# A change to a kernel

A Trainium2 kernel in raw Bass. Each change is traced through the code before it is run; then its result is given, and at the end why.

## The inputs

From the reference program:

~~~python
D_MODEL = 2048
BATCH = 1
SEQ = 512
DEPTH = 1
MIX_WIDTH = D_MODEL
GLA_HEADS = 4
GLA_DV = MIX_WIDTH // 2 // GLA_HEADS
GLA_DK = GLA_DV // 2
GLA_RANK = 16
GLA_TAU = 16.0
GLA_CHUNK = 64
ATT_HEADS = 16
ATT_HD = (MIX_WIDTH - GLA_HEADS * GLA_DV) // ATT_HEADS
DILATED_PATTERNS = ((128, 1), (512, 4), (2048, 16))
PEER_NKEYS = 128
PEER_EXPERTS = PEER_NKEYS * PEER_NKEYS
PEER_HEADS = 8
PEER_TOPK = 16
PEER_DQ = 256
PEER_TOKEN_BLOCK = 64
EPS = 1e-6
NEG = -1e30
GLA_QK = GLA_HEADS * GLA_DK
GLA_V = GLA_HEADS * GLA_DV
ATT_W = ATT_HEADS * ATT_HD
IN_SPLITS = (GLA_QK, GLA_QK, GLA_V, GLA_V, GLA_RANK, GLA_RANK, ATT_W, ATT_W, ATT_W)
IN_WIDTH = sum(IN_SPLITS)
kernel_name = "hymba_gla_dilated_peer_encoder"
_drawn_inputs = setup_inputs
def setup_inputs(seed: int = 0) -> dict:
    key = jax.random.key(seed)
    ks = jax.random.split(key, 20)
    nrm = lambda k, shape, scale: jax.random.normal(k, shape, jnp.float32) * scale
    L = DEPTH
    return {
        "x": nrm(ks[0], (BATCH, SEQ, D_MODEL), 1.0),
        "norm1_g": 1.0 + nrm(ks[1], (L, D_MODEL), 0.02),
        "w_in": nrm(ks[2], (L, D_MODEL, IN_WIDTH), D_MODEL ** -0.5),
        "gla_gate_up_f": nrm(ks[3], (L, GLA_RANK, GLA_QK), GLA_RANK ** -0.5),
        "gla_gate_bias_f": nrm(ks[4], (L, GLA_QK), 0.1),
        "gla_gate_up_b": nrm(ks[5], (L, GLA_RANK, GLA_QK), GLA_RANK ** -0.5),
        "gla_gate_bias_b": nrm(ks[6], (L, GLA_QK), 0.1),
        "gla_norm_g": 1.0 + nrm(ks[7], (L, GLA_DV), 0.02),
        "att_norm_g": 1.0 + nrm(ks[8], (L, ATT_W), 0.02),
        "w_out": nrm(ks[9], (L, MIX_WIDTH, D_MODEL), MIX_WIDTH ** -0.5),
        "norm2_g": 1.0 + nrm(ks[10], (L, D_MODEL), 0.02),
        "peer_w_q": nrm(ks[11], (L, D_MODEL, PEER_HEADS * PEER_DQ), D_MODEL ** -0.5),
        "peer_sub_keys": nrm(ks[12], (L, PEER_HEADS, 2, PEER_NKEYS, PEER_DQ // 2), (PEER_DQ // 2) ** -0.5),
        "peer_u": nrm(ks[13], (L, PEER_EXPERTS, D_MODEL), D_MODEL ** -0.5),
        "peer_v": nrm(ks[14], (L, PEER_EXPERTS, D_MODEL), 0.5),
        "final_norm_g": 1.0 + nrm(ks[15], (D_MODEL,), 0.02),
    }
def setup_inputs(seed=0):
    import zlib
    import numpy as np
    out = dict(_drawn_inputs(seed))
    spreads = {}
    factors = {}
    for name, (base, spread) in spreads.items():
        noise = np.random.default_rng([zlib.crc32(name.encode()), seed]).standard_normal(out[name].shape)
        drawn = base * np.exp(spread * noise) if base else spread * noise
        out[name] = __import__('jax').numpy.asarray(drawn.astype(out[name].dtype))
    for name, factor in factors.items():
        out[name] = (out[name] * factor).astype(out[name].dtype)
    return out
~~~

## The kernel

This version passes the check below. Parts that the changes do not touch are left out, as marked.

~~~python
from collections import namedtuple
from contextlib import ExitStack
import concourse.bass as bass
import numpy as np
from concourse import mybir
F32 = mybir.dt.float32
U8 = mybir.dt.uint8
F32R = mybir.dt.float32r
U32 = mybir.dt.uint32
ALU = mybir.AluOpType
ACT = mybir.ActivationFunctionType
AX = mybir.AxisListType
P = 128
T = 512
TT = T // P
D = 2048
KD = D // P
GLA_HEADS, DK, DV, RANK, CHUNK = 4, 128, 256, 16, 64
NC = T // CHUNK
DVT = DV // P
ATT_HEADS, HD = 16, 64
NKEYS, PEER_HEADS, TOPK = 128, 8, 16
# ... lines 23 to 27 left out
JOB_GATE = 0
GROUP = 6
NGLA = GLA_HEADS
# ... lines 31 to 41 stand in the diff
NVEC = V_SLOPE + ATT_HEADS
VEC_TOP = 52
BANKS_FREE, HOT_FREE = 4, 2
KV_BANKS = (2, 3, 4, 7)
VEC_GLA, VEC_ATT = 8, 34
U1 = 16
U2 = 16
TB = T // U2
VG = 4
# ... lines 51 to 54 left out
def job(first, per, i, j):
    slot = (first + j) % 2
    return Job(first + per * i + j, slot, (first + j - slot) // 2 + (per // 2) * i)
class Chain:
    def __init__(self, eng, sem):
        self.eng, self.sem, self.n, self.base = eng, sem, 0, 0
    def __call__(self, ins):
        self.n += 1
        ins.then_inc(self.sem, 1)
        self.eng.wait_ge(self.sem, self.base + self.n)
# ... lines 65 to 70 left out
def layer(nc, x_t, weights, peer_v, sub_keys, vectors, gate_up, dist, count, ident, scan_mask, steps, out_t,
          stop_after=None):
    with ExitStack() as ctx:
        def sb(name, shape, dt=F32):
            return ctx.enter_context(nc.sbuf_tensor(name, shape, dt))
        def sem(name):
            return ctx.enter_context(nc.semaphore(name))
        psum = ctx.enter_context(nc.psum_tensor("psum", [P, 8, T], F32))
        act_hi, act_lo = sb("act_hi", [P, KD, T], F32R), sb("act_lo", [P, KD, T], F32R)
        raw = sb("raw", [P, 2, KD, P])
        w_hi, w_lo = sb("w_hi", [P, 2, KD, P], F32R), sb("w_lo", [P, 2, KD, P], F32R)
        cur = sb("cur", [P, KD, T])
        work = sb("work", [P, 28, T])
# ... lines 84 to 88 left out
        gate_dram = nc.dram_tensor("gate_dram", [U2, P, NKEYS * TB], F32, kind="Internal").ap()
        s_raw = [sem("s_raw0"), sem("s_raw1")]
        s_hi, s_lo = sem("s_hi"), sem("s_lo")
        s_jobmm, s_jobev = sem("s_jobmm"), sem("s_jobev")
        s_const, s_ones, s_mask, s_dbg = sem("s_const"), sem("s_ones"), sem("s_mask"), sem("s_dbg")
        s_x = [sem(f"s_x{q}") for q in range(4)]
        s_sq, s_add, s_ssmm, s_rinv, s_r = sem("s_sq"), sem("s_add"), sem("s_ssmm"), sem("s_rinv"), sem("s_r")
        s_n, s_nhi, s_nlo = sem("s_n"), sem("s_nhi"), sem("s_nlo")
        s_vec, s_act = sem("s_vec"), sem("s_act")
        s_take = sem("s_take")
        s_up, s_z, s_zb, s_ln, s_cum, s_exc, s_e, s_dec = [sem(n) for n in (
            "s_up", "s_z", "s_zb", "s_ln", "s_cum", "s_exc", "s_e", "s_dec")]
        s_qk, s_vtp, s_vt, s_att, s_ate, s_atm, s_ats, s_ktp, s_kt = [sem(n) for n in (
            "s_qk", "s_vtp", "s_vt", "s_att", "s_ate", "s_atm", "s_ats", "s_ktp", "s_kt")]
        s_kv, s_st, s_o, s_osq, s_oss, s_ginv, s_gr, s_sil, s_y = [sem(n) for n in (
            "s_kv", "s_st", "s_o", "s_osq", "s_oss", "s_ginv", "s_gr", "s_sil", "s_y")]
# ... lines 105 to 110 stand in the diff
        s_tke, s_tkx, s_route, s_rtp, s_rt = sem("s_tke"), sem("s_tkx"), sem("s_route"), sem("s_rtp"), sem("s_rt")
        s_gst, s_gd = [sem(f"s_gst{n}") for n in range(4)], [sem(f"s_gd{n}") for n in range(2)]
        s_hot, s_gmm, s_gev = sem("s_hot"), sem("s_gmm"), sem("s_gev")
        s_v, s_a, s_g = [sem(f"s_v{n}") for n in range(VG)], [sem(f"s_a{n}") for n in range(VG)], [sem("s_g0"), sem("s_g1")]
        s_vh, s_vl, s_w, s_wh, s_wl, s_vmm = [sem(n) for n in ("s_vh", "s_vl", "s_w", "s_wh", "s_wl", "s_vmm")]
        s_hl, s_vend, s_vev, s_fin, s_out = sem("s_hl"), sem("s_vend"), sem("s_vev"), sem("s_fin"), sem("s_out")
        block = ctx.enter_context(nc.Block())
        up, gates_in = sb("up", [32 + RANK, DK]), sb("gates_in", [P, T])
        gd, gup = gates_in[0:32 + RANK], gates_in[64:96 + RANK]
# ... lines 120 to 128 stand in the diff
        vt = work[:, 25:27].rearrange("p a (b e) -> p (a b) e", e=DV)
        at = work[:, 27].rearrange("p (d a c) -> p d a c", d=2, c=CHUNK)
        at_sum = sb("at_sum", [P, NC // 2, P])
        osq, sil, g_r, g_ri = work[:, 19:21], work[:, 12:14], work[:, 14], work[:, 15]
        state = cur[:, 8:16]
        logit, prob, prob_t = work[:, 12:14], work[:, 14:16], work[:, 16:18]
        dist_t = work[:, 18:22]
        count_t = work[:, 22].bitcast(U8).rearrange("p (b t) -> p b t", t=T)
        va = work[:, 24:27].rearrange("p a b -> p (a b)")[:, 0:16 * (HD + 1)].rearrange(
# ... lines 138 to 143 stand in the diff
        tk_in, tk_cut = [work[:, 4, 256 * n:256 * n + 256].rearrange("p (c k) -> p c k", c=2) for n in range(2)]
        pair_sum, pair_cut = work[:, 5, 0:256], work[:, 5, 256:512]
        picked, chosen = [work[:, 6, 256 * n:256 * n + 256].rearrange("p (a b) -> p a b", b=TOPK) for n in range(2)]
        tiny = work[:, 7].rearrange("p (n k) -> p n k", k=TOPK)
# ... lines 148 to 161 stand in the diff
        g_hi, g_lo = [x[:, :, :, :].rearrange("p s k c -> p (s k c)").rearrange("p (n t) -> p n t", t=T) for x in (w_hi, w_lo)]
        @block.sync
        def _(sp):
            for n in range(2):
                sp.dma_start(raw[:, n], weights[n].rearrange("p (k c) -> p k c", c=P)).then_inc(s_raw[n], 16)
            last = JOB_Q + 1 if stop_after == "mix" else NJOBS
            with sp.Fori(0, (last - 3) // 2) as i:
                for j in range(2):
                    J = job(2, 2, i, j)
                    sp.wait_ge(s_lo, J.n - 1)
                    sp.dma_start(raw[:, J.slot], weights[bass.ds(J.n, 1)].rearrange("o p (k c) -> p (o k) c", c=P)
                                 ).then_inc(s_raw[J.slot], 16)
            for n in range(2 + 2 * ((last - 3) // 2), last):
                sp.wait_ge(s_lo, n - 1)
                sp.dma_start(raw[:, n % 2], weights[n].rearrange("p (k c) -> p k c", c=P)).then_inc(s_raw[n % 2], 16)
            if stop_after == "mix":
                return
            def v_tile(half, i, r, e, early):
                n = NKEYS * half + 8 * i + 4 * r + e
                if not early:
                    sp.wait_ge(s_vl, n - 3)
                rows = bass.ds(8 * i + 4 * r + e, 1)
                sp.dma_start(v_raw[:, e], peer_v.rearrange("(m p) d -> m p d", p=P)[rows, :, HALF * half:HALF * (half + 1)]
                             .rearrange("o p d -> p (o d)")).then_inc(s_v[e], 16)
            def w_tiles(half, i, r, first):
                n = NKEYS * half + 8 * i + 4 * r
# ... lines 188 to 194 stand in the diff
                if not first:
                    sp.wait_ge(s_w, n - 3)
                sp.dma_start(a_t[:, e], gelu_dram[bass.ds(8 * i + 4 * r + e, 1)].rearrange("o p t -> p (o t)")
                             ).then_inc(s_a[e], 16)
# ... lines 199 to 217 stand in the diff
                        sp.dma_start(cur[:, 8 * k:8 * k + 8], h_dram[:, 8 * k:8 * k + 8]).then_inc(s_hl, 16)
                with sp.Fori(1 - half, VR // 2) as i:
                    v_round(i)
        @block.gpsimd
        def _(pool):
            for q in range(4):
                pool.dma_start(cur[:, 4 * q:4 * q + 4], x_t[:, 4 * q:4 * q + 4]).then_inc(s_x[q], 16)
# ... lines 225 to 236 left out
                            out=a, in_=a, compare_op=ALU.is_ge, fill=0.0, base=0,
                            pattern=[[0, NC // 2], [1 - 2 * d, CHUNK]], channel_multiplier=2 * d - 1,
                        ).then_inc(s_atm, 1)
# ... lines 240 to 251 stand in the diff
            pool.wait_ge(s_jobev, JOB_Q)
            for q in range(4):
                pool.dma_start(h_dram[:, 4 * q:4 * q + 4], cur[:, 4 * q:4 * q + 4]).then_inc(s_hsaved, 16)
            pool.wait_ge(s_hsaved, 64)
            if stop_after == "mix":
                pool.dma_start(out_t.rearrange("(k p) t -> p k t", p=P), cur[:, :]).then_inc(s_dbg, 16)
                pool.wait_ge(s_dbg, 16)
                return
            pool.wait_ge(s_nlo, 3 * KD)
            pool.dma_start(count_up, steps).then_inc(s_keys, 16)
            def store_gelu(i, j):
                pool.wait_ge(s_jobev, 4 * i + (JOB_U + j + 1))
                pool.dma_start(gelu_dram[bass.ds(4 * i + j, 1)].rearrange("o p t -> p (o t)"), gelu_t[:, j]).then_inc(s_gst[j], 16)
            with pool.Fori(0, U1) as i:
                for j in range(4):
                    store_gelu(i, j)
            with pool.Fori(0, U2 // 2) as i:
                for r in range(2):
                    for j in range(4):
                        store_gelu(2 * i + (U1 + r), j)
                    pool.wait_ge(s_gev, 16 * i + 8 * r + 8 + BANKS_FREE)
                    pool.dma_start(gate_dram[bass.ds(2 * i + r, 1)].rearrange("o p c -> p (o c)"),
                                   gate_t[:, r].rearrange("p i t -> p (i t)")).then_inc(s_gd[r], 16)
# ... lines 275 to 280 left out
        def _(act):
            link = Chain(act, s_act)
            act.sem_inc(s_gev, BANKS_FREE)
            def split(J, first=False):
                act.wait_ge(s_raw[J.slot], 16 * (J.use + 1))
                if not first:
                    act.wait_ge(s_jobmm, J.n - 1)
                nc.scalar.copy(w_hi[:, J.slot], raw[:, J.slot]).then_inc(s_hi, 1)
# ... lines 289 to 291 left out
            def square(stage, k, slot, src):
                if not (isinstance(k, int) and k < SQ_BASE[stage] + 2):
                    act.wait_ge(s_add, k - 1)
                nc.scalar.activation(sq_tmp[stage][:, slot], src, ACT.Square).then_inc(s_sq, 1)
# ... lines 296 to 298 left out
            def halves(k, src, made):
                if made:
                    act.wait_ge(s_n, made)
                nc.scalar.copy(act_hi[:, k], src).then_inc(s_nhi, 1)
# ... lines 303 to 311 left out
            for j in range(GROUP):
                J = job(JOB_GROUPS, 0, 0, j)
# ... lines 314 to 324 left out
            with act.Fori(0, NGLA) as h:
# ... lines 326 to 346 left out
                def scores(d):
                    act.wait_ge(s_att, 2 * h + d + 1)
                    nc.scalar.copy(at[:, d].rearrange("p a c -> p (a c)"), psum[:, 4, 256 * d:256 * d + 256]).then_inc(s_ate, 1)
                    act.wait_ge(s_ktp, 2 * h + d + 1)
                    nc.scalar.copy(kt[:, d], psum[:, 2 + d]).then_inc(s_kt, 1)
# ... lines 352 to 362 left out
                for p in range(PARTS):
                    next_jobs(p, JOB_GROUPS + GROUP, h, h + 1)
                    if p in at_part:
# ... lines 366 to 375 stand in the diff
                            act.wait_ge(s_ptp, 16 * g + p - 1)
                        nc.scalar.activation(prob[:, p % 2], logit[:, p % 2], ACT.Exp,
                                             bias=negmax[:, p % 2:p % 2 + 1]).then_inc(s_p, 1)
                    if not jobs:
                        if p == 0:
                            act.wait_ge(s_take, NGLA + NATT)
                            act.wait_ge(s_ot, 2 * NATT - 2)
# ... lines 383 to 391 stand in the diff
            with act.Fori(0, NATT - 1) as g:
                attention(g, first, g, True)
# ... lines 394 to 407 stand in the diff
            if stop_after == "mix":
                return
            act.wait_ge(s_hsaved, 64)
            with act.Fori(0, PEER_HEADS) as i:
                for j in range(2):
# ... lines 413 to 415 left out
                    nc.scalar.copy(cur[:, :].rearrange("p (a q) t -> p a (q t)", a=TT)[:, :, bass.ds(2 * P * i + P * j, P)],
                                   psum[:, 2 + j].rearrange("p (a k) -> p a k", k=NKEYS)).then_inc(s_sc, 1)
            def gelu(J, j, stores):
                act.wait_ge(s_jobmm, J.n + 1)
                if stores is not None:
                    act.wait_ge(s_gst[j], 16 * stores)
                nc.scalar.activation(gelu_t[:, j], psum[:, J.slot], ACT.Gelu).then_inc(s_jobev, 1)
# ... lines 423 to 454 left out
            def v_highs(half, i, r, e, early=False):
# ... lines 456 to 459 left out
                nc.scalar.copy(v_hi[:, e], v_raw[:, e]).then_inc(s_vh, 1)
                act.wait_ge(s_w, n + 1)
                nc.scalar.copy(g_hi[:, e], weight_t[:, e % 2]).then_inc(s_wh, 1)
            for half in range(2):
# ... lines 464 to 470 left out
                with act.Fori(1, VR // 2) as i:
                    for r in range(2):
                        for e in range(VG):
                            v_highs(half, i, r, e)
            for m in range(HT, KD):
                act.wait_ge(s_vev, m + 1)
                square(3, SQ_BASE[3] + m, m % 2, cur[:, m])
# ... lines 478 to 495 stand in the diff
                for third in range(3):
                    part(J, third, first, ready)
            def sum_squares(stage):
                pe.wait_ge(s_add, (*SQ_BASE[1:], 3 * KD + 8)[stage])
                nc.tensor.matmul(psum[:, 2], ones[:, :], sq_sum[stage], start=True, stop=True).then_inc(s_ssmm, 1)
            def tile_halves(stage, k):
                pe.wait_ge(s_nlo, stage * KD + k + 1)
# ... lines 503 to 509 left out
            with pe.Fori(0, NGLA) as h:
# ... lines 511 to 515 left out
                def v_rows():
                    pe.wait_ge(s_take, h + 1)
                    for t in range(DVT):
                        for a in range(TT):
                            last = nc.tensor.transpose(psum[:, 5 + t, a * P:(a + 1) * P], taken[:, 2 + t, a * P:(a + 1) * P],
                                                       idn[:, :])
                    last.then_inc(s_vtp, 1)
                def scores(d):
# ... lines 524 to 526 left out
                    for c in range(NC):
                        t = slice(CHUNK * c, CHUNK * (c + 1))
                        o = psum[64 * (c % 2):64 * (c % 2) + 64, 4, 256 * d + CHUNK * (c // 2):256 * d + CHUNK * (c // 2 + 1)]
                        last = nc.tensor.matmul(o, kd[:, d, t], qd[:, d, t], start=True, stop=True)
                    last.then_inc(s_att, 1)
                    for a in range(TT):
                        last = nc.tensor.transpose(psum[:, 2 + d, a * P:(a + 1) * P], ke[:, a * P:(a + 1) * P], idn[:, :])
# ... lines 534 to 548 left out
                def outputs():
                    pe.wait_ge(s_ats, 2 * h + 2)
                    pe.wait_ge(s_st, 14 * h + 14)
                    for t in range(DVT):
                        for a in range(NC // 2):
                            pair = slice(P * a, P * (a + 1))
                            nc.tensor.matmul(psum[:, 5 + t, pair], vt[:, a, t * P:(t + 1) * P], at_sum[:, a, :],
                                             start=True, stop=False)
                            for c in (2 * a, 2 * a + 1):
                                for d in range(2):
                                    if (c, d) in ((0, 0), (NC - 1, 1)):
                                        continue
                                    cols = slice(CHUNK * c, CHUNK * (c + 1))
                                    last = nc.tensor.matmul(
# ... lines 563 to 565 left out
                def mean_square():
                    for t in range(DVT):
                        pe.wait_ge(s_osq, 2 * h + t + 1)
                        last = nc.tensor.matmul(psum[:, 2], ones[:, :], osq[:, t], start=(t == 0), stop=(t == DVT - 1))
# ... lines 570 to 576 left out
            def attention(g, first, i, jobs):
                def v_rows(pr):
                    if pr == 0:
                        pe.wait_ge(s_take, NGLA + g + 1)
                    for a in range(TT):
                        last = nc.tensor.transpose(psum[:, 7 - pr, a * P:(a + 1) * P], taken[:, 3 * pr + 2, a * P:(a + 1) * P],
                                                   idn[:, :])
                    last.then_inc(s_avp, 1)
                def out_rows(pr):
# ... lines 586 to 590 left out
                    for a in range(TT):
                        last = nc.tensor.transpose(psum[:, 7, a * P:(a + 1) * P], att_rows[:, a, :], idn[:, :])
                    last.then_inc(s_otp, 1)
# ... lines 594 to 599 stand in the diff
                    if p < 16:
                        pr, hd, a = p // 8, (p // 4) % 2, p % 4
                        r = slice(HD * hd, HD * hd + HD)
                        nc.tensor.matmul(psum[:, 2 + p % 2], taken[r, 3 * pr, a * P:(a + 1) * P], taken[r, 3 * pr + 1, :],
                                         start=True, stop=True).then_inc(s_qkm, 1)
                    if 1 <= p <= 16:
                        u = p - 1
                        pe.wait_ge(s_p, 16 * g + u + 1)
                        if u >= 2:
                            pe.wait_ge(s_pt, 16 * g + u - 1)
                        for s in range(TT):
                            last = nc.tensor.transpose(psum[:, 4 + u % 2, s * P:(s + 1) * P], prob[:, u % 2, s * P:(s + 1) * P],
                                                       idn[:, :])
                        last.then_inc(s_ptp, 1)
                    if p == 10:
                        out_rows(0)
                    if p >= 2:
# ... lines 617 to 623 left out
                        for s in range(TT):
                            last = nc.tensor.matmul(psum[:, 6, (u % 2) * P:(u % 2) * P + HD + 1],
                                                    prob_t[:, u % 2, s * P:(s + 1) * P], va[:, pr, s, hd, :],
                                                    start=(s == 0), stop=(s == TT - 1))
                        last.then_inc(s_pv, 1)
                out_rows(1)
            first = JOB_GROUPS + GROUP * (NGLA + 1)
# ... lines 631 to 645 stand in the diff
            def key_scores(i, j):
                pe.wait_ge(s_jobev, 2 * i + (JOB_Q + j + 1))
                for a in range(TT):
                    last = nc.tensor.matmul(psum[:, 2 + j, a * P:(a + 1) * P], q_t[:, j, a * P:(a + 1) * P],
                                            keys[:, bass.ds(2 * i + j, 1)].rearrange("p o k -> p (o k)"), start=True, stop=True)
                last.then_inc(s_scp, 1)
            def query_pair(i, ready=None):
                whole(job(JOB_Q, 2, i, 0), ready=ready)
                part(job(JOB_Q, 2, i, 1), 0)
                if ready:
                    pe.wait_ge(s_keys, 32)
                key_scores(i, 0)
                part(job(JOB_Q, 2, i, 1), 1)
                part(job(JOB_Q, 2, i, 1), 2)
                key_scores(i, 1)
            query_pair(0, lambda k: tile_halves(2, k))
            with pe.Fori(1, PEER_HEADS) as i:
# ... lines 663 to 666 left out
            pe.wait_ge(s_route, 6 * U1)
            pe.wait_ge(s_sc, 2 * PEER_HEADS)
            for x in range(3):
                for a in range(TT):
                    last = nc.tensor.transpose(psum[:, 2 + x, a * P:(a + 1) * P], routed[:, x, a * P:(a + 1) * P], idn[:, :])
                last.then_inc(s_rtp, 1)
            def outer(i, r, q):
# ... lines 674 to 677 left out
                pe.wait_ge(s_gev, n - 3 + BANKS_FREE)
                for t in range(4):
                    o = psum[:, 2 + q % 4, t * P:(t + 1) * P]
                    last = nc.tensor.matmul(o, hot2[:, 4 * (q % 2) + t], hot1[:, 4 * (q % 2) + t], start=True, stop=True)
                last.then_inc(s_gmm, 1)
            with pe.Fori(0, U2 // 2) as i:
                for r in range(2):
                    for j in range(4):
                        J = job(JOB_U + 4 * U1, 8, i, 4 * r + j)
# ... lines 687 to 691 left out
            def v_products(half, i, r, e, first=False, final=False):
# ... lines 693 to 695 left out
                for m in range(HT):
# ... lines 697 to 701 left out
                    last = nc.tensor.matmul(psum[:, m], v_lo[:, e, c], g_hi[:, e], start=False, stop=final)
# ... lines 703 to 719 left out
        def _(vec_e):
            dve = vec_e
            link = Chain(dve, s_vec)
            def rest(J):
                dve.wait_ge(s_hi, J.n + 1)
                nc.vector.tensor_tensor(w_lo[:, J.slot], raw[:, J.slot], w_hi[:, J.slot].bitcast(F32), ALU.subtract
                                        ).then_inc(s_lo, 1)
# ... lines 727 to 729 left out
            def add_square(stage, k, slot):
                dve.wait_ge(s_sq, k + 1)
                if isinstance(k, int) and k == SQ_BASE[stage]:
                    nc.vector.tensor_copy(sq_sum[stage], sq_tmp[stage][:, slot]).then_inc(s_add, 1)
                else:
                    dve.wait_ge(s_add, k)
                    nc.vector.tensor_tensor(sq_sum[stage], sq_sum[stage], sq_tmp[stage][:, slot], ALU.add).then_inc(s_add, 1)
# ... lines 737 to 740 left out
            def low(stage, k, src):
                dve.wait_ge(s_nhi, stage * KD + k + 1)
                nc.vector.tensor_tensor(act_lo[:, k], src, act_hi[:, k].bitcast(F32), ALU.subtract).then_inc(s_nlo, 1)
# ... lines 744 to 849 left out
            def attention(g, first, i, jobs):
                def take():
                    dve.wait_ge(s_jobev, GROUP * (NGLA + g + 1) + JOB_GROUPS)
                    q_in, q_out = fresh.rearrange("p (r j) t -> p r j t", j=3), taken.rearrange("p (r j) t -> p r j t", j=3)
                    link(nc.vector.tensor_scalar(q_out[:, :, 0], q_in[:, :, 0], float(HD) ** -0.5, None, ALU.mult))
                    nc.vector.tensor_copy(q_out[:, :, 1:3], q_in[:, :, 1:3]).then_inc(s_take, 1)
# ... lines 856 to 860 left out
                def out_tile(pr):
                    dve.wait_ge(s_otp, 2 * g + pr + 1)
                    nc.vector.tensor_copy(cur[:, bass.ds(2 * g + (8 + pr), 1)].rearrange("p o t -> p (o t)"), psum[:, 7]
                                          ).then_inc(s_ot, 1)
                for p in range(PARTS):
                    if p == 0:
# ... lines 867 to 872 stand in the diff
                        if p >= 2:
                            dve.wait_ge(s_p, 16 * g + p - 1)
                            dve.wait_ge(s_sb, 16 * g + p - 1)
# ... lines 876 to 886 left out
                                                count_t[:, :, (u % 4) * P:(u % 4 + 1) * P], ALU.mult).then_inc(s_pt, 1)
                    if p == 10:
                        out_tile(0)
# ... lines 890 to 897 stand in the diff
                        dve.wait_ge(s_pv, 16 * g + u + 1)
                        if u:
                            dve.wait_ge(s_nrm, 16 * g + u)
# ... lines 901 to 909 left out
            first = JOB_GROUPS + GROUP * (NGLA + 1)
            with dve.Fori(0, NATT - 1) as g:
                link.enter(g, VEC_ATT)
                attention(g, first, g, True)
# ... lines 914 to 931 stand in the diff
                return
            with dve.Fori(0, PEER_HEADS) as i:
                for j in range(2):
                    rest(job(JOB_Q + 1, 2, i, j))
# ... lines 936 to 985 left out
            def hot(i, r, q):
                n = 16 * i + 8 * r + q
                dve.wait_ge(s_gmm, n - 1 + HOT_FREE)
                for t in range(4):
                    col = slice(4 * q + t, 4 * q + t + 1)
                    nc.vector.tensor_scalar(hot2[:, 4 * (q % 2) + t], count_up, route_tb[:, r, 2, col], None, ALU.is_equal)
                    last = nc.vector.tensor_scalar(hot1[:, 4 * (q % 2) + t], count_up, route_tb[:, r, 1, col],
                                                   route_tb[:, r, 0, col], ALU.is_equal, ALU.mult)
                last.then_inc(s_hot, 1)
            dve.wait_ge(s_rt, 3)
            def u2_round(i, last=False):
                for r in range(2):
                    link(nc.vector.tensor_copy(route_tb[:, r], routed_t[:, :, bass.ds(2 * TB * i + TB * r, TB)]))
                    for j in range(4):
                        hot(i, r, 2 * j)
                        hot(i, r, 2 * j + 1)
                        if not (last and r == 1 and j == 3):
                            rest(job(JOB_U + 4 * U1 + 1, 8, i, 4 * r + j))
                    dve.wait_ge(s_hot, 16 * i + 8 * r + 8)
            with dve.Fori(0, U2 // 2 - 1) as i:
                link.enter(i, 2)
# ... lines 1007 to 1012 stand in the diff
                    dve.wait_ge(s_g[r], 16 * (i + (16 * half + 1)))
                dve.wait_ge(s_a[e], 16 * (2 * i + (32 * half + r + 1)))
# ... lines 1015 to 1021 stand in the diff
                dve.wait_ge(s_wh, n + 1)
                nc.vector.tensor_tensor(g_lo[:, e], weight_t[:, e % 2], g_hi[:, e].bitcast(F32), ALU.subtract).then_inc(s_wl, 1)
# ... lines 1024 to 1030 stand in the diff
                with dve.Fori(1, VR // 2) as i:
# ... lines 1032 to 1037 stand in the diff
                        dve.wait_ge(s_vend, (HT - 1) * half + m + 1)
                    else:
                        dve.wait_ge(s_vmm, NKEYS * (half + 1))
                    nc.vector.tensor_tensor(cur[:, HT * half + m], cur[:, HT * half + m], psum[:, m], ALU.add).then_inc(s_vev, 1)
# ... lines 1042 to 1048 left out
def weight_tiles(w):
    n = w.shape[1] // P
    return w.reshape(KD, P, n, P).transpose(2, 1, 0, 3).reshape(n, P, KD * P)
# ... lines 1052 to 1060 left out
    return tiles(dist), tiles(count), np.eye(P, dtype=np.float32), mask, steps
def layout(a):
# ... lines 1063 to 1068 left out
    cols = [gate]
    for h in range(GLA_HEADS):
        k, v = slice(DK * h, DK * (h + 1)), slice(DV * h, DV * (h + 1))
        cols += [gq[:, k], gk[:, k], gv[:, v], gr[:, v]]
    for h in range(ATT_HEADS // 2):
# ... lines 1074 to 1081 stand in the diff
    vectors = np.concatenate([col(a["norm1_g"][0]), col(a["norm2_g"][0]), col(a["final_norm_g"]), col(a["att_norm_g"][0]),
                              col(a["gla_norm_g"][0]), bias.reshape(-1, P).T, slopes], axis=1)
    gate_up = np.zeros((32 + RANK, qk), np.float32)
# ... lines 1085 to 1104 left out
~~~

## The check

Each version is built for the chip and then run in the instruction-level simulator with its race detector on. The run must end, and the outputs must be finite and agree with the reference within bounds. A version can fail by a data race, a semaphore race, a deadlock, NaN or inf, wrong values, a read of memory that it has not written, or a refusal by the build. The simulator fills memory that was never written with NaN and refuses most reads of bytes that still belong to an earlier tile. The race detector takes semaphore waits and drains, with what follows from them, as order. Queue order serves between TensorE's matmuls and transposes, except in the row-tile case below; on another engine it does not order a compute instruction's write after an earlier compute instruction's read, whatever the distance. It also counts as data races, when nothing orders them, two engines on one PSUM bank and 32-partition quadrant, reads included; two matmuls from different row tiles of one tiling mode into one bank and quadrant; and two Pool instructions in which different Q7 cores both read or both write the same 16 partitions, the cores being counted from each operand's start partition. A wait on an engine's compute instruction covers its earlier compute instructions. Most reads of SBUF or PSUM bytes last written under another tensor's name are refused, padding included.

## Change 1, to the kernel above

~~~diff
--- before.py
+++ after.py
@@ -31,11 +31,16 @@
 NATT = ATT_HEADS // 4
 JOB_GROUPS = 1
 JOB_OUT = JOB_GROUPS + GROUP * (NGLA + NATT)
+HK = KD // 2
+NPAIR = 7
+JOB_WHOLE = JOB_OUT + NPAIR
+JOB_ATT = JOB_WHOLE + 2
 JOB_Q = JOB_OUT + KD
 JOB_U = JOB_Q + 2 * PEER_HEADS
 NJOBS = JOB_U + NKEYS
 SQ_BASE = (0, KD, KD + 8, 2 * KD + 8)
-Y_SQUARES, Y_HALVES = (0, 1, 2, 3, 4, 5, 13), (5, 6, 7, 8, 9, 10, 11, 12)
+Y_SQUARES, Y_HALVES = (2, 3, 4, 5, 6, 7, 13), (0, 0, 0, 1, 1, 1, 2, 2)
+PAIR_PART = 2
 PARTS = 3 * GROUP
 CUT = (0, 6, 11, KD)
 V_N1, V_N2, V_NF, V_ATT, V_GLA, V_BIAS, V_SLOPE = 0, KD, 2 * KD, 3 * KD, 3 * KD + 8, 3 * KD + 10, 3 * KD + 18
@@ -105,6 +110,7 @@
         s_tab = sem("s_tab")
         s_avp, s_av, s_qkm, s_sb, s_p, s_ptp, s_pt, s_pv, s_nrm, s_otp, s_ot = [sem(n) for n in (
             "s_avp", "s_av", "s_qkm", "s_sb", "s_p", "s_ptp", "s_pt", "s_pv", "s_nrm", "s_otp", "s_ot")]
+        s_half, s_halfev = sem("s_half"), sem("s_halfev")
         s_xr, s_hsaved, s_qt = [sem("s_xr0"), sem("s_xr1")], sem("s_hsaved"), sem("s_qt")
         s_keys, s_scp, s_sc = sem("s_keys"), sem("s_scp"), sem("s_sc")
         s_apart = sem("s_apart")
@@ -120,9 +126,9 @@
         bias, dec, slope = small[:, 0:2], small[:, 2:18].rearrange("p (d n) -> p d n", d=2), small[:, 18:22]
         negmax, rden = small[:, 22:24], small[:, 24:25]
         fresh, taken = work[:, 0:6], work[:, 6:12]
-        n_tmp = work[:, 0:2]
+        n_tmp = work[:, 6:8]
         sq_tmp, sq_sum, r_t = [(x, x, x, y) for x, y in (
-            (work[:, 2:4], work[:, 12:14]), (work[:, 5], work[:, 14]), (work[:, 4], work[:, 15]))]
+            (work[:, 8:12:3], work[:, 12:14]), (work[:, 4], work[:, 14]), (work[:, 5], work[:, 15]))]
         zb, ab, la, cum, exc = [work[:, 12 + n] for n in range(5)]
         qd, kd, ke, mask = work[:, 17:19], work[:, 19:21], work[:, 21], work[:, 22]
         kt = work[:, 23:25]
@@ -138,6 +144,8 @@
             "p (r s h e) -> p r s h e", r=2, s=TT, h=2)
         att_rows = work[:, 27].rearrange("p (a e) -> p a e", e=P)
         x_res = work[:, 12:14]
+        partial = [cur[:, m] for m in range(HK)] + [work[:, m] for m in range(4)] + [
+            at_sum[:, :, :].rearrange("p a c -> p (a c)"), gates_in[:, :]]
         q_t, keys = work[:, 14:16], work[:, 16:20].rearrange("p a b -> p (a b)").rearrange("p (n k) -> p n k", k=NKEYS)
         score_t = cur[:, :].rearrange("p a b -> p (a b)")
         gelu_t = work[:, 0:4]
@@ -148,14 +156,14 @@
         val, idx, idx_f = tiny[:, 0:2], tiny[:, 2:4].bitcast(U32), tiny[:, 4:6]
         top, place, place_2, place_f = tiny[:, 6:8], tiny[:, 8].bitcast(U32), tiny[:, 9:11].bitcast(U32), tiny[:, 11:13]
         top_exp, tk_neg, tk_sum, tk_inv = tiny[:, 13:15], tiny[:, 15, 0:2], tiny[:, 15, 2:4], tiny[:, 15, 4:6]
-        count_up = work[:, 8, 0:NKEYS]
+        count_up = work[:, 19, T - NKEYS:T]
         routed = work[:, 9:12]
         routed_t = work[:, 12:15]
         hot2 = work[:, 15:17].rearrange("p a b -> p (a b)").rearrange("p (n k) -> p n k", k=NKEYS)
         hot1 = work[:, 17:19].rearrange("p a b -> p (a b)").rearrange("p (n k) -> p n k", k=NKEYS)
         route_tb = work[:, 19, 0:6 * TB].rearrange("p (r x t) -> p r x t", r=2, x=3)
         gate_t = cur[:, :].rearrange("p (r a) t -> p r (a t)", r=2).rearrange("p r (i t) -> p r i t", t=TB)
-        g_t = work[:, 0:8].rearrange("p (r a) t -> p r (a t)", r=2).rearrange("p r (b e t) -> p r b e t", b=U2, e=VG)
+        g_t = [work[:, a:a + 4].rearrange("p a t -> p (a t)").rearrange("p (b e t) -> p b e t", b=U2, e=VG) for a in (4, 0)]
         a_t, weight_t = work[:, 8:12], work[:, 16:18]
         v_raw = work[:, 20:28].rearrange("p a t -> p (a t)").rearrange("p (n c) -> p n c", c=HALF)
         v_hi, v_lo = [x[:, :, :].rearrange("p a t -> p (a t)").rearrange("p (n c) -> p n c", c=HALF) for x in (act_hi, act_lo)]
@@ -188,7 +196,7 @@
                 if not first:
                     sp.wait_ge(s_w, n - 4)
                 m = (8 * i + 4 * r) * TB
-                sp.dma_start(g_t[:, r].rearrange("p b e t -> p b (e t)"),
+                sp.dma_start(g_t[r].rearrange("p b e t -> p b (e t)"),
                              gate_dram[:, :, bass.ds(m, VG * TB)].rearrange("b p c -> p b c")).then_inc(s_g[r], 16)
             def a_tile(half, i, r, e, first):
                 n = NKEYS * half + 8 * i + 4 * r + e
@@ -199,19 +207,27 @@
             sp.wait_ge(s_sc, 2 * PEER_HEADS)
             for e in range(VG):
                 v_tile(0, 0, 0, e, True)
-            for n in range(4):
-                sp.wait_ge(s_gst[n], 16 * (U1 + U2))
-            for n in range(2):
-                sp.wait_ge(s_gd[n], 16 * U2 // 2)
+            for e in range(VG):
+                sp.wait_ge(s_gst[e], 16 * (U1 + U2 - 1))
+            sp.wait_ge(s_rtp, 3)
+            for e in range(VG):
+                a_tile(0, 0, 0, e, True)
+            sp.wait_ge(s_gd[0], 16 * U2 // 2)
+            sp.wait_ge(s_gd[1], 16 * (U2 // 2 - 1))
+            sp.dma_start(g_t[0][:, 0:U2 - 1].rearrange("p b e t -> p b (e t)"),
+                         gate_dram[0:U2 - 1, :, 0:VG * TB].rearrange("b p c -> p b c")).then_inc(s_g[0], 16)
+            for e in range(VG):
+                sp.wait_ge(s_gst[e], 16 * (U1 + U2))
+            sp.wait_ge(s_gd[1], 16 * U2 // 2)
             for half in range(2):
                 def v_round(i, first=False):
                     for r in range(2):
+                        if first and r == 0:
+                            continue
                         w_tiles(half, i, r, first)
                         for e in range(VG):
-                            early = first and r == 0
-                            a_tile(half, i, r, e, early)
-                            if not early:
-                                v_tile(half, i, r, e, False)
+                            a_tile(half, i, r, e, False)
+                            v_tile(half, i, r, e, False)
                 if half == 0:
                     v_round(0, True)
                     for k in range(2):
@@ -240,12 +256,18 @@
             pool.wait_ge(s_y, 2 * NGLA)
             pool.dma_start(dist_t, dist).then_inc(s_tab, 16)
             pool.dma_start(work[:, 12:16], count).then_inc(s_tab, 16)
-            pool.wait_ge(s_nlo, 2 * KD)
+            pool.wait_ge(s_p, 16 * NATT)
             for n in range(2):
+                pool.dma_start(x_res[:, n], x_t[:, 2 * NPAIR + n]).then_inc(s_xr[n], 16)
+            for n in range(2):
+                pool.wait_ge(s_jobev, JOB_WHOLE + n + 1)
                 pool.dma_start(x_res[:, n], x_t[:, n]).then_inc(s_xr[n], 16)
-            with pool.Fori(0, KD // 2 - 1) as i:
+            with pool.Fori(0, NPAIR - 1) as i:
                 for j in range(2):
-                    pool.wait_ge(s_jobev, 2 * i + (JOB_OUT + j + 1))
+                    if j == 0:
+                        pool.wait_ge(s_halfev, i + (NPAIR + 1))
+                    else:
+                        pool.wait_ge(s_jobev, i + (JOB_ATT + 1))
                     pool.dma_start(x_res[:, j], x_t[:, bass.ds(2 * i + (2 + j), 1)].rearrange("p o t -> p (o t)")
                                    ).then_inc(s_xr[j], 16)
             pool.dma_start(keys, sub_keys).then_inc(s_keys, 16)
@@ -366,10 +388,25 @@
                         at_part[p]()
                 evacuate(job(JOB_GROUPS + GROUP, GROUP, h, GROUP - 1), fresh[:, GROUP - 1])
                 link.leave(NGLA)
+            def half_sum(n):
+                if n == 0:
+                    act.wait_ge(s_take, NGLA + NATT)
+                    act.wait_ge(s_nlo, KD + HK)
+                if n % 2 == 0:
+                    act.wait_ge(s_half, n // 2 + 1)
+                    nc.scalar.copy(partial[n], psum[:, 0]).then_inc(s_halfev, 1)
+                else:
+                    act.wait_ge(s_jobmm, JOB_OUT + n // 2 + 1)
+                    nc.scalar.copy(partial[n], psum[:, 1]).then_inc(s_jobev, 1)
             def attention(g, first, i, jobs, more=True):
                 for p in range(PARTS):
                     if jobs:
                         next_jobs(p, first, i, NGLA + g + 1, more)
+                    n = p - PAIR_PART
+                    if not jobs and 0 <= n < 2 * NPAIR and n % 2 == 0:
+                        split(job(JOB_OUT + 1, 0, 0, n // 2))
+                    if not jobs and 1 <= n <= 2 * NPAIR:
+                        half_sum(n - 1)
                     if p < 16:
                         act.wait_ge(s_sb, 16 * g + p + 1)
                         if p >= 2:
@@ -383,9 +420,10 @@
                         if p in Y_SQUARES:
                             if p == Y_SQUARES[6]:
                                 act.wait_ge(s_ot, 2 * NATT - 1)
-                            square(1, KD + Y_SQUARES.index(p), Y_SQUARES.index(p) % 2, cur[:, 8 + Y_SQUARES.index(p)])
-                        if p in Y_HALVES:
-                            halves(Y_HALVES.index(p), cur[:, Y_HALVES.index(p)], 0)
+                            square(1, KD + Y_SQUARES.index(p), Y_SQUARES.index(p) % 2, cur[:, HK + Y_SQUARES.index(p)])
+                        for k in range(HK):
+                            if Y_HALVES[k] == p:
+                                halves(k, cur[:, k], 0)
                 if jobs:
                     evacuate(job(first, GROUP, i, GROUP - 1), fresh[:, GROUP - 1])
             first = JOB_GROUPS + GROUP * (NGLA + 1)
@@ -394,14 +432,32 @@
             attention(NATT - 1, 0, 0, False)
             act.wait_ge(s_ot, 2 * NATT)
             square(1, KD + 7, 1, cur[:, KD - 1])
+            split(job(JOB_WHOLE + 1, 0, 0, 0))
             root(1)
             for k in range(8, KD):
                 halves(k, n_tmp[:, k % 2], KD + k - 7)
-            with act.Fori(0, KD // 2) as i:
+            for n in range(2):
+                split(job(JOB_WHOLE + 2, 0, 0, n))
+                act.wait_ge(s_jobev, JOB_WHOLE + n + 1)
+                square(2, SQ_BASE[2] + n, n, cur[:, 2 * NPAIR + n])
+            def pair_squares(i, a):
                 for j in range(2):
-                    split(job(JOB_OUT + 1, 2, i, j))
-                    act.wait_ge(s_jobev, 2 * i + (JOB_OUT + j + 1))
-                    square(2, 2 * i + (KD + 8 + j), j, cur[:, bass.ds(2 * i + j, 1)].rearrange("p o t -> p (o t)"))
+                    if j == 0:
+                        act.wait_ge(s_halfev, 2 * i + (NPAIR + a + 1))
+                    else:
+                        act.wait_ge(s_jobev, 2 * i + (JOB_ATT + a + 1))
+                    square(2, 4 * i + (SQ_BASE[2] + 2 + 2 * a + j), j,
+                           cur[:, bass.ds(4 * i + (2 * a + j), 1)].rearrange("p o t -> p (o t)"))
+            with act.Fori(0, NPAIR // 2) as i:
+                for a in range(2):
+                    pair_squares(i, a)
+                    split(job(JOB_ATT + 2, 2, i, a))
+            for j in range(2):
+                if j == 0:
+                    act.wait_ge(s_halfev, 2 * NPAIR)
+                else:
+                    act.wait_ge(s_jobev, JOB_Q)
+                square(2, SQ_BASE[2] + KD - 2 + j, j, cur[:, 2 * NPAIR - 2 + j])
             root(2)
             for k in range(KD):
                 halves(k, n_tmp[:, k % 2], KD + 8 + k + 1)
@@ -478,18 +534,20 @@
             root(3)
         @block.tensor
         def _(pe):
+            def products(o, slot, shift, ks, first_k, last_k, ready=None):
+                for k in ks:
+                    if ready:
+                        ready(k)
+                    nc.tensor.matmul(o, w_hi[:, slot, k + shift], act_hi[:, k], start=(k == first_k), stop=False)
+                    nc.tensor.matmul(o, w_hi[:, slot, k + shift], act_lo[:, k], start=False, stop=False)
+                    last = nc.tensor.matmul(o, w_lo[:, slot, k + shift], act_hi[:, k], start=False, stop=(k == last_k))
+                return last
             def part(J, third, first=False, ready=None):
                 if third == 0:
                     pe.wait_ge(s_lo, J.n + 1)
                     if not first:
                         pe.wait_ge(s_jobev, J.n - 1)
-                for k in range(CUT[third], CUT[third + 1]):
-                    if ready:
-                        ready(k)
-                    o = psum[:, J.slot]
-                    nc.tensor.matmul(o, w_hi[:, J.slot, k], act_hi[:, k], start=(k == 0), stop=False)
-                    nc.tensor.matmul(o, w_hi[:, J.slot, k], act_lo[:, k], start=False, stop=False)
-                    last = nc.tensor.matmul(o, w_lo[:, J.slot, k], act_hi[:, k], start=False, stop=(k == KD - 1))
+                last = products(psum[:, J.slot], J.slot, 0, range(CUT[third], CUT[third + 1]), 0, KD - 1, ready)
                 if third == 2:
                     last.then_inc(s_jobmm, 1)
             def whole(J, first=False, ready=None):
@@ -594,6 +652,19 @@
                 for p in range(PARTS):
                     if jobs:
                         part(job(first, GROUP, i, p // 3), p % 3)
+                    n = p - PAIR_PART
+                    if not jobs and 0 <= n < 2 * NPAIR:
+                        if n % 2 == 0:
+                            pe.wait_ge(s_lo, JOB_OUT + n // 2 + 1)
+                        if n < 2:
+                            pe.wait_ge(s_jobev, JOB_OUT)
+                        elif n % 2 == 0:
+                            pe.wait_ge(s_halfev, n // 2)
+                        else:
+                            pe.wait_ge(s_jobev, JOB_OUT + n // 2)
+                        products(psum[:, n % 2], (JOB_OUT + n // 2) % 2, HK * (n % 2), range(HK), 0, HK - 1,
+                                 (lambda k: tile_halves(1, k)) if n == 0 else None
+                                 ).then_inc(s_jobmm if n % 2 else s_half, 1)
                     if p == 0:
                         v_rows(0)
                         v_rows(1)
@@ -631,15 +702,30 @@
             with pe.Fori(0, NATT - 1) as g:
                 attention(g, first, g, True)
             attention(NATT - 1, 0, 0, False)
-            def y_ready(k):
-                if k == 8:
+            for n in range(2):
+                pe.wait_ge(s_lo, JOB_WHOLE + n + 1)
+                if n:
+                    pe.wait_ge(s_jobev, JOB_WHOLE)
                     sum_squares(1)
-                tile_halves(1, k)
-            whole(job(JOB_OUT, 2, 0, 0), ready=y_ready)
-            whole(job(JOB_OUT, 2, 0, 1))
-            with pe.Fori(1, KD // 2) as i:
+                else:
+                    pe.wait_ge(s_halfev, NPAIR)
+                products(psum[:, n], n, 0, range(HK), 0, KD - 1)
+            for n in range(2):
+                products(psum[:, n], n, 0, range(HK, KD), 0, KD - 1, lambda k: tile_halves(1, k)).then_inc(s_jobmm, 1)
+            def pair(i, a):
                 for j in range(2):
-                    whole(job(JOB_OUT, 2, i, j))
+                    if j == 0:
+                        pe.wait_ge(s_lo, 2 * i + (JOB_ATT + a + 1))
+                        pe.wait_ge(s_jobev, 2 * i + (JOB_WHOLE + 1 + a))
+                        pe.wait_ge(s_halfev, 2 * i + (NPAIR + a))
+                    else:
+                        pe.wait_ge(s_jobev, 2 * i + (JOB_ATT + a))
+                    products(psum[:, j], a, HK * (j - 1), range(HK, KD), HK, KD - 1
+                             ).then_inc(s_jobmm if j else s_half, 1)
+            with pe.Fori(0, NPAIR // 2) as i:
+                for a in range(2):
+                    pair(i, a)
+            pair(NPAIR // 2, 0)
             sum_squares(2)
             if stop_after == "mix":
                 return
@@ -867,6 +953,9 @@
                         take()
                     if jobs and p % 3 == 0:
                         rest(job(first + 1, GROUP, i, p // 3))
+                    n = p - PAIR_PART
+                    if not jobs and 0 <= n < 2 * NPAIR and n % 2 == 0:
+                        rest(job(JOB_OUT + 1, 0, 0, n // 2))
                     if p < 16:
                         hd, a = p // 4, p % 4
                         dve.wait_ge(s_qkm, 16 * g + p + 1)
@@ -890,8 +979,9 @@
                     if not jobs:
                         if p in Y_SQUARES:
                             add_square(1, KD + Y_SQUARES.index(p), Y_SQUARES.index(p) % 2)
-                        if p in Y_HALVES:
-                            low(1, Y_HALVES.index(p), cur[:, Y_HALVES.index(p)])
+                        for k in range(HK):
+                            if Y_HALVES[k] == p:
+                                low(1, k, cur[:, k])
                     if p >= 2:
                         u = p - 2
                         hd = (u // 4) % 2
@@ -914,18 +1004,28 @@
                 link.leave(NATT - 1)
             attention(NATT - 1, 0, 0, False)
             add_square(1, KD + 7, 1)
+            rest(job(JOB_WHOLE + 1, 0, 0, 0))
             rms(1, 8 * P)
             normed(1, 8, V_ATT, KD)
-            link(nc.vector.memset(sq_sum[2], 0.0))
-            with dve.Fori(0, KD // 2) as i:
+            for n in range(2):
+                rest(job(JOB_WHOLE + 2, 0, 0, n))
+                dve.wait_ge(s_jobmm, JOB_WHOLE + n + 1)
+                dve.wait_ge(s_xr[n], 16)
+                nc.vector.tensor_tensor(cur[:, 2 * NPAIR + n], psum[:, n], x_res[:, n], ALU.add).then_inc(s_jobev, 1)
+                add_square(2, SQ_BASE[2] + n, n)
+            for a in range(NPAIR):
+                if a:
+                    rest(job(JOB_ATT + 1, 0, 0, a))
                 for j in range(2):
-                    J = job(JOB_OUT, 2, i, j)
-                    rest(job(JOB_OUT + 1, 2, i, j))
-                    dve.wait_ge(s_jobmm, J.n + 1)
-                    dve.wait_ge(s_xr[j], 16 * i + 16)
-                    nc.vector.tensor_tensor(cur[:, bass.ds(2 * i + j, 1)].rearrange("p o t -> p (o t)"), psum[:, J.slot],
-                                            x_res[:, j], ALU.add).then_inc(s_jobev, 1)
-                    add_square(2, 2 * i + (KD + 8 + j), j)
+                    m = 2 * a + j
+                    if j == 0:
+                        dve.wait_ge(s_half, NPAIR + a + 1)
+                    else:
+                        dve.wait_ge(s_jobmm, JOB_ATT + a + 1)
+                    dve.wait_ge(s_xr[j], 16 * (a + 2))
+                    link(nc.vector.tensor_tensor(x_res[:, j], psum[:, j], x_res[:, j], ALU.add))
+                    nc.vector.tensor_tensor(cur[:, m], x_res[:, j], partial[m], ALU.add).then_inc(s_jobev if j else s_halfev, 1)
+                    add_square(2, SQ_BASE[2] + 2 + m, j)
             rms(2, D)
             normed(2, 0, V_N2, KD + 8)
             if stop_after == "mix":
@@ -1007,6 +1107,8 @@
                 u2_round(i)
                 link.leave(U2 // 2 - 1)
             u2_round(U2 // 2 - 1, last=True)
+            dve.wait_ge(s_gev, 8 * U2 + BANKS_FREE)
+            link(nc.vector.tensor_copy(g_t[0][:, U2 - 1], gate_t[:, 1, 0:VG]))
             def v_rest(half, i, r, e, early=False):
                 n = NKEYS * half + 8 * i + 4 * r + e
                 if e == 0:
@@ -1015,7 +1117,7 @@
                 if not (early and r == 0 and e < 2):
                     dve.wait_ge(s_wh, n - 1)
                     dve.wait_ge(s_wl, n - 1)
-                nc.vector.tensor_tensor(weight_t[:, e % 2].rearrange("p (b t) -> p b t", t=TB), g_t[:, r, :, e],
+                nc.vector.tensor_tensor(weight_t[:, e % 2].rearrange("p (b t) -> p b t", t=TB), g_t[r][:, :, e],
                                         a_t[:, e].rearrange("p (b t) -> p b t", t=TB), ALU.mult).then_inc(s_w, 1)
                 dve.wait_ge(s_vh, n + 1)
                 nc.vector.tensor_tensor(v_lo[:, e], v_raw[:, e], v_hi[:, e].bitcast(F32), ALU.subtract).then_inc(s_vl, 1)
@@ -1024,7 +1126,8 @@
             for half in range(2):
                 for r in range(2):
                     for e in range(VG):
-                        v_rest(half, 0, r, e, half == 0)
+                        if not (half and r == e == 0):
+                            v_rest(half, 0, r, e, half == 0)
                         if half:
                             m = VG * r + e
                             add_square(3, SQ_BASE[3] + m, m % 2)
@@ -1032,6 +1135,8 @@
                     for r in range(2):
                         for e in range(VG):
                             v_rest(half, i, r, e)
+                if half == 0:
+                    v_rest(1, 0, 0, 0)
                 dve.wait_ge(s_hl, 32)
                 for m in range(HT):
                     if m < HT - 1:
@@ -1074,8 +1179,10 @@
         c = slice(P * h, P * (h + 1))
         cols += [aq[:, c], ak[:, c], av[:, c]]
     cols += [a["w_out"][0], a["peer_w_q"][0], a["peer_u"][0].T]
-    weights = np.concatenate([weight_tiles(np.concatenate(cols[:1 + 4 * GLA_HEADS + 3 * ATT_HEADS // 2], axis=1))]
-                             + [weight_tiles(c) for c in cols[-3:]])
+    w_out, *rest = [weight_tiles(c) for c in cols[-3:]]
+    pairs = w_out[:2 * NPAIR].reshape(NPAIR, 2, P, 2, HK * P).transpose(3, 0, 2, 1, 4).reshape(2, NPAIR, P, KD * P)
+    weights = np.concatenate([weight_tiles(np.concatenate(cols[:1 + 4 * GLA_HEADS + 3 * ATT_HEADS // 2], axis=1)),
+                              pairs[0], w_out[2 * NPAIR:], pairs[1], *rest])
     col = lambda v: v.reshape(-1, P).T
     bias = np.stack([a["gla_gate_bias_f"][0].reshape(GLA_HEADS, DK), a["gla_gate_bias_b"][0].reshape(GLA_HEADS, DK)], 1)
     slopes = np.tile((2.0 ** (-8.0 * np.arange(1, ATT_HEADS + 1) / ATT_HEADS)).astype(np.float32), (P, 1))
~~~

### Trace

**Step 1. Hunks in order.**
- Constants: HK=8, NPAIR=7, JOB_OUT=1+6·8=49, JOB_WHOLE=56, JOB_ATT=58, JOB_Q=65. `Y_SQUARES` and `Y_HALVES` become earlier parts, and PAIR_PART=2.
- New semaphores `s_half`, `s_halfev`.
- `n_tmp` moves to work 6:8, `sq_tmp` to work 8 and 11; `sq_sum` and `r_t` of stages 0 to 2 swap work 4 and 5.
- `partial`: cur 0..7, work 0..3, `at_sum`, `gates_in`.
- `count_up` moves to work 19; `g_t` becomes a list over work 4:8 and 0:4.
- SP: `g_t[r]`; the first a tiles and gate tiles load earlier, in a split form.
- Pool: residual loads into `x_res` reordered behind `s_p`, `s_jobev`, `s_halfev`.
- ACT: `half_sum`, splits inside the last attention, `pair_squares`.
- PE: `products`, pair products on banks 0 and 1 inside the last attention, then whole tiles 14 and 15, then `pair`.
- DVE: `rest` inside the last attention, `low` grouped by `Y_HALVES`, residual sums through `link`.
- DVE tail: copy into `g_t[0][:, U2 - 1]`; the first `v_rest` of half 1 moves ahead of the `s_hl` wait.
- `layout`: weights of `w_out` split into two sets of pairs.

**Step 2. Do weights, slots and shifts agree?** `pairs` has axes (half, pair, p, tile, k·c). Job 49+a carries tile 2a at k 0..7 and tile 2a+1 at 8..15, both from the lower contraction half. The product uses `HK * (n % 2)` with `range(HK)`, so n=3 reads rows 8..15 of job 50 in slot 0. In `pair`, `HK * (j - 1)` with k=8..15 gives rows 0..7 for j=0 and 8..15 for j=1. Slots: 49 is 1, 56 is 0, 57 is 1, and 58+2i+a is a. The mapping is consistent.

**Step 3. Are all jobs split once?** ACT in attention: `split(job(JOB_OUT + 1, 0, 0, n // 2))` for n=0,2,..,12 gives 50..56; then 57; then 58 and 59; then `JOB_ATT + 2` over i=0..2, a=0,1 gives 60..65. DVE `rest` gives 50..56, 57, 58, 59, then 59+a for a=1..6, so 60..65. The two lists match and end at JOB_Q, as the removed loop did.

**Step 4. Banks 0 and 1 in the last attention.** n=0 and n=1 wait `s_jobev >= 49`, which every earlier job meets. n=2 waits `s_halfev >= 1`, which `half_sum(0)` raises. n=3 waits `s_jobev >= 50`, which `half_sum(1)` raises. n=12 waits `s_halfev >= 6`, n=13 `s_jobev >= 55`. Each bank is refilled only after its copy. `half_sum(n-1)` runs at ACT part p=n+2 and needs PE's part p-1, so these waits point backward by one part.

**Step 5. Do the operands of n=0 arrive in time?** Here the wait is in the same part as its producer, so the order in each engine matters. The last attention is called with g=3 and jobs False.

PE, part p=2: n=0, so before anything else it runs
`products(..., (lambda k: tile_halves(1, k)) if n == 0 else None)`,
and `tile_halves` is `pe.wait_ge(s_nlo, stage * KD + k + 1)`. For k=6 this needs `s_nlo >= 23`, for k=7 it needs 24. Only after those products comes the `if p < 16:` block with the matmul that has `.then_inc(s_qkm, 1)`. At entry to p=2, `s_qkm` is 48+2=50.

DVE raises `s_nlo`: `for k in range(HK): if Y_HALVES[k] == p: low(1, k, cur[:, k])`. With `(0, 0, 0, 1, 1, 1, 2, 2)`:
- p=0: k=0,1,2, so `s_nlo` reaches 19.
- p=1: k=3,4,5, so `s_nlo` reaches 22.
- p=2: k=6,7, to 24.

Inside part 2 DVE first does `rest(job(JOB_OUT + 1, 0, 0, 0))`, then enters `if p < 16:` with `dve.wait_ge(s_qkm, 16 * g + p + 1)`, that is 51. The `low` calls stand further down, after the `if p == 10` lines.

So PE needs `s_nlo` 23 before it issues the qk matmul of part 2, and DVE needs that very matmul (`s_qkm` 51) before it can raise `s_nlo` to 23.

**Step 6. Is there another source of either count?** `s_qkm` has one printed increment, in PE's part block, one per p. The PE lines between the loop head and that block are all printed in the hunk, and they issue no qk matmul ahead. `s_nlo` rises in `low`, on DVE in program order. Could ACT break it? `halves(6)` at ACT part 2 comes after `act.wait_ge(s_sb, 16 * g + p + 1)`, 51; `s_sb` of part 2 depends on DVE's qk result of that part, so ACT is behind the same circle. The split of job 50 waits `s_jobmm >= 49`, already met, and does not help.

Does PE's reordering help? The Trainium skill's TensorE page limits that reorder to pulling LDWEIGHTS ahead, with MATMULs in program order; the qk matmul of part 2 stays behind the products. The cycle holds on every schedule.

**Step 7. Can anything fail before part 2 of the last attention?** Stage 0 uses work 4 to 8 and 11 before `fresh` and `taken` are filled; `take` waits for `s_jobev`, which comes after the jobs that read the normalised tiles. ACT's early `halves` at p=0 overwrite `act_hi` after `s_take >= 8`; `take` for g=3 waits `s_jobev >= 49`, so job 48's matmuls have finished. That closes.

Squares now write work 8 and 11, the v rows of `taken`. PE transposes those at p=0. The first square stands at p=2 behind `s_sb` 51, so it is never reached. `x_res` loads wait on `s_p >= 64`, also never reached.

**Step 8. Remaining places, briefly.** `pair` j=0 at i=0, a=0 waits `s_jobev >= 57` and `s_halfev >= 7`: bank 0 last held tile 14, evacuated as jobev 57. j=1 waits 58. Consistent. DVE's sum of `x_res` and `partial[m]` has both operands in SBUF, so the single-PSUM-input rule is kept. The `g_t[0]` tail copy waits for all gate evacuations; its reader waits are partly in lines left out. None of this is met by a run.

**Step 9. Weighing.** One fault is certain: at part 2 of the last attention PE waits for `low` of k=6,7, while DVE waits for the qk matmul queued behind that wait. Nothing found earlier stops the run. The forecast is a hang in which PE, DVE and ACT stand still, and SP and Pool stop behind them.

Verdict before the run: it deadlocks (chance of passing: 3 in 100).

### Result

The version deadlocked.

~~~text
DeadlockException: Deadlock detected!
simulate(): machine quiescent with 29 timeline(s) still parked — deadlock:
  core 0 I-1088: parked on SemWait { wait: SyncWait { sync_type: semaphore, id: 155, ant_name: Some("s_sb"), wait_mode: sem_ge_imm, wait_value: Some(51), wait_reg: None }, receive_overhead_ns: 4 }
  core 0 I-3582: parked on SemWait { wait: SyncWait { sync_type: semaphore, id: 121, ant_name: Some("s_nlo"), wait_mode: sem_ge_imm, wait_value: Some(23), wait_reg: None }, receive_overhead_ns: 29 }
  core 0 I-463: parked on SemWait { wait: SyncWait { sync_type: semaphore, id: 156, ant_name: Some("s_p"), wait_mode: sem_ge_imm, wait_value: Some(64), wait_reg: None }, receive_overhead_ns: 8 }
  core 0 I-7637: parked on SemWait { wait: SyncWait { sync_type: semaphore, id: 154, ant_name: Some("s_qkm"), wait_mode: sem_ge_imm, wait_value: Some(51), wait_reg: None }, receive_overhead_ns: 11 }
[cut]
~~~

## Trying a fix

Step 5 found it: I-3582 is PE at s_nlo 23, I-7637 DVE at s_qkm 51, I-1088 ACT at s_sb 51. Tiles 6 and 7 must be halved by part 1. Separately, count_up overlaps keys[15] before its scores; gates_in is free.

~~~diff
--- before.py
+++ after.py
@@ -40,5 +40,5 @@
 NJOBS = JOB_U + NKEYS
 SQ_BASE = (0, KD, KD + 8, 2 * KD + 8)
-Y_SQUARES, Y_HALVES = (2, 3, 4, 5, 6, 7, 13), (0, 0, 0, 1, 1, 1, 2, 2)
+Y_SQUARES, Y_HALVES = (2, 3, 4, 5, 6, 7, 13), (0, 0, 0, 1, 1, 1, 1, 1)
 PAIR_PART = 2
 PARTS = 3 * GROUP
@@ -157,5 +157,5 @@
         top, place, place_2, place_f = tiny[:, 6:8], tiny[:, 8].bitcast(U32), tiny[:, 9:11].bitcast(U32), tiny[:, 11:13]
         top_exp, tk_neg, tk_sum, tk_inv = tiny[:, 13:15], tiny[:, 15, 0:2], tiny[:, 15, 2:4], tiny[:, 15, 4:6]
-        count_up = work[:, 19, T - NKEYS:T]
+        count_up = gates_in[:, 0:NKEYS]
         routed = work[:, 9:12]
         routed_t = work[:, 12:15]
~~~

ACT and DVE now bring s_nlo to 24 in part 1, whose qk matmul precedes PE's first product, so the circle opens. Columns 384 to 511 of work 19 are keys[15]; gates_in is last read as partial[13], before s_nlo reaches 48, so the count_up load there is ordered. The risk is a left-out use of gates_in or another slip in the long tail, none of which has run yet. Chance of passing: 72 in 100.

The patched version passed the check.

The run confirms that the patched version completes correctly in the simulator; it was not run on a chip. The first edit cures the deadlock and gives up only the later place of tiles 6 and 7. "must be halved by part 1" is too strong: part 2 would do, with `low` above DVE's `s_qkm` wait and `halves` above ACT's `s_sb` wait, since `low` waits for `halves` through `s_nhi`. No run tested the `count_up` edit alone, and "gates_in is free" rests partly on left-out lines.

## Why change 1 failed

The rule comes from the code: a wait must not need an increment that its own engine's later instruction enables. Before the change `y_ready` ran after the attention, so later halves were harmless. A chip would hang too: these are plain semaphore waits, and the TensorE page keeps MATMULs in program order.

A second fault shows in the printed lines, though no run reached it. `count_up` at `work[:, 19, T - NKEYS:T]` lies on the last 128 columns of `keys` (`work[:, 16:20]`). Its load is issued after `s_nlo` 48, with no wait on the load of `keys`, and PE's `pe.wait_ge(s_keys, 32)` holds the key scores back until both loads are done. The rule is that two buffers may share bytes only where the later write is ordered after the earlier one's last read. Before the change `count_up` stood at `work[:, 8, 0:NKEYS]`, apart from `keys`. In the patched version it lies in another tensor, so the wait for 32 can stay.

The trace in hindsight. The forecast was right. Step 5 decided it, with the counts on both sides. Step 6 rightly excluded another source of the counts in the printed lines; its statement that `s_sb` of part 2 depends on DVE's qk result rested on left-out lines, and the park on `s_sb` supports it. Step 7's forecast that the loads behind `s_p` 64 are never reached is confirmed for the failing version. Step 8's `pair` waits and tail copy were first run in the patched version, which passed with them unchanged. Step 1 is false in one point: `Y_HALVES` moves to earlier parts, while `Y_SQUARES` moves later, from parts 0 to 5 to parts 2 to 7, with 13 unchanged. Step 1 also notes the move of `count_up` to work 19, but no step sees that it overlaps `keys`.

To carry over. When products are moved into an interleaved loop, compare the count each new wait needs in a part with what the producing engine has raised before its own first wait in that part on the waiting engine's later instruction. When a buffer is moved, compare its new columns with every view of the same tensor that is still to be read.
